# A change to a kernel

A Trainium2 kernel in Tile. Each change is traced through the code before it is run; then its result is given, and at the end why.

## The inputs

From the reference program:

~~~python
D_MODEL = 1024
BATCH = 1
SEQ = 256
DEPTH = 2
N_MIXERS = 2
N_EVEN = (DEPTH + 1) // 2
N_ODD = DEPTH // 2
ALPHA = (2.0 * DEPTH) ** 0.25
BETA_INIT = (8.0 * DEPTH) ** -0.25
LN_EPS = 1e-5
GDN_K_HEADS = 4
GDN_V_HEADS = 8
GDN_HEAD_K = 128
GDN_HEAD_V = 128
GDN_KDIM = GDN_K_HEADS * GDN_HEAD_K
GDN_VDIM = GDN_V_HEADS * GDN_HEAD_V
GDN_CONV = 4
GDN_CHUNK = 64
GDN_QKV = 2 * GDN_KDIM + GDN_VDIM
GDN_IN = GDN_QKV + GDN_VDIM + 2 * GDN_V_HEADS
GDN_EPS = 1e-6
SWA_Q_HEADS = 16
SWA_KV_HEADS = 2
SWA_GROUP = SWA_Q_HEADS // SWA_KV_HEADS
SWA_HEAD_DIM = 64
SWA_WINDOW = 128
SWA_BLOCK = 128
SWA_QDIM = SWA_Q_HEADS * SWA_HEAD_DIM
SWA_KVDIM = SWA_KV_HEADS * SWA_HEAD_DIM
SWA_IN = SWA_QDIM + 2 * SWA_KVDIM
REL_BUCKETS = 32
REL_MAX_DIST = 128
FFN_DIM = 2816
N_EXPERTS = 8
TOP_K = 2
EXPERT_DIM = 3584
kernel_name = 'hybrid_gdn_swa_moe_deepnorm'
~~~

The reference program's inputs, by name, type and shape:

~~~text
x: float32 [1, 256, 1024]
a_w_in: float32 [1, 1024, 3088]
a_conv_w: float32 [1, 4, 2048]
a_a_log: float32 [1, 8]
a_dt_bias: float32 [1, 8]
a_norm_w: float32 [1, 128]
a_w_out: float32 [1, 1024, 1024]
b_w_in: float32 [1, 1024, 1280]
b_b_in: float32 [1, 1280]
b_sinks: float32 [1, 16]
b_w_out: float32 [1, 1024, 1024]
rel_bias: float32 [32, 16]
ffn_w_gate: float32 [1, 1024, 2816]
ffn_w_up: float32 [1, 1024, 2816]
ffn_w_down: float32 [1, 2816, 1024]
moe_router: float32 [1, 1024, 8]
moe_w_gate: float32 [1, 8, 1024, 3584]
moe_w_up: float32 [1, 8, 1024, 3584]
moe_w_down: float32 [1, 8, 3584, 1024]
ln_g: float32 [2, 2, 1024]
ln_b: float32 [2, 2, 1024]
~~~

## The kernel

This version passes the check below. Parts that the changes do not touch are left out, as marked.

~~~python
import math
from contextlib import ExitStack
from itertools import chain, cycle
import concourse.bass as bass
import concourse.tile as tile
from concourse import mybir
from concourse._compat import with_exitstack
import concourse._compat as _compat
def _warn_once_fixed(msg, *args, **kwargs):
    pass
_compat.warn_once_per_call_stack = _warn_once_fixed
try:
# ... lines 13 to 22 left out
P = 128
D = 1024
T = 256
KC = D // P
# ... lines 27 to 30 left out
E = 8
NE = 8
# ... lines 33 to 39 left out
C_EX, C_SP, C_W = 896, 904, 906
SPARE = E * P
ROWS = SPARE + T
HALF = P // 2
PAD = 30
def constants():
    import numpy as np
    c = np.zeros((P, C_W + D), np.float32)
    i = np.arange(P)
    c[:, C_ID:C_ID + P] = np.eye(P)
    c[:, C_TRIU:C_TRIU + P] = i[:, None] <= i[None, :]
    c[:, C_TRIS:C_TRIS + P] = i[:, None] < i[None, :]
    c[:, C_IOTA:C_IOTA + P] = i[None, :]
    c[:, C_J:C_J + P] = np.eye(P)[:, ::-1]
    for n, b in enumerate((16, 32)):
        top = i[(i // b) % 2 == 0]
        c[:, C_MB + 64 * n:C_MB + 64 * (n + 1)] = i[:, None] // b == top[None, :] // b + 1
    c[:, C_EX:C_EX + E] = P * np.arange(E)[None, :]
    c[:, C_SP:C_SP + 2] = SPARE + i[:, None] + P * np.arange(2)[None, :]
    df = np.maximum(i, 1).astype(np.float32)
    large = 16 + (np.log(df / np.float32(16)) / np.float32(math.log(8.0)) * np.float32(16)).astype(np.int32)
    bucket = np.where(i < 16, i, np.minimum(large, 31))
    c[:32, C_OH:C_OH + P] = bucket[None, :] == np.arange(32)[:, None]
    return c
@with_exitstack
def kernel_body(ctx: ExitStack, tc: tile.TileContext, A, out):
    nc = tc.nc
    V, S, G, PE = nc.vector, nc.scalar, nc.gpsimd, nc.tensor
    small = ctx.enter_context(tc.tile_pool(name="small", bufs=2))
    small.tile([P, PAD], F32, name="pad", bufs=1)
    per = ctx.enter_context(tc.tile_pool(name="per", bufs=1))
    ps_pool = ctx.enter_context(tc.tile_pool(name="ps", bufs=1, space=bass.MemoryType.PSUM))
    ps_bufs = {"mm": 2, "tr": 2, "acc": 4}
    dram = ctx.enter_context(tc.tile_pool(name="dram", bufs=1, space=bass.MemoryType.DRAM))
    ring_a = ctx.enter_context(tc.tile_pool(name="ring_a", bufs=3))
    split = ctx.enter_context(tc.tile_pool(name="split", bufs=4))
    ident = per.tile([P, P], F32, name="ident")
    cst = per.tile([P, C_EX - P], F32, name="cst")
    def cs(c, n=P):
        return cst[:, c - P:c - P + n]
    triu, tris, iota, flip = cs(C_TRIU), cs(C_TRIS), cs(C_IOTA), cs(C_J)
    def bank(tag):
        return ps_pool.tile([P, 512], F32, name=tag, tag=tag, bufs=ps_bufs[tag])
    def mm(n=512):
        return bank("mm")[:, :n]
    def trb():
        return bank("tr")
    def accb():
        return bank("acc")
    def raw_in(pool, tag, **kw):
        return lambda: pool.tile([P, 2048], F32, name="raw", tag=tag, **kw)
    base = [raw_in(ring_a, "raw")] * 3
    raws = [cycle(base)]
    def more_ring(c, name, bufs, keep=()):
        pool = c.enter_context(tc.tile_pool(name=name, bufs=bufs))
        turns = base + [raw_in(pool, "raw")] * bufs + list(keep)
        def go():
            while True:
                turns.append(turns.pop(0))
                yield turns[-1]
        raws[0] = go()
        return turns
    quanta = [4]
    behind = [None]
    turn = [None]
    subs = []
    def unit(src, a, b, pieces=1):
        raw = next(raws[0])()
        n = a * b
        for c in range(pieces):
            w = slice(c * b // pieces, (c + 1) * b // pieces)
            nc.sync.dma_start(raw[:, :n].rearrange("p (a b) -> p a b", a=a)[:, :, w], src[:, :, w])
        hi = split.tile([P, 2048], F32R, name="hi", tag="hi")
        lo = split.tile([P, 2048], F32R, name="lo", tag="lo")
        nq = quanta[0]
        with ExitStack() as late:
            if behind[0] is not None:
                late.enter_context(tc.issue_after(behind[0].ins))
            for q in range(nq):
                c = slice(q * n // nq, (q + 1) * n // nq)
# ... lines 120 to 125 stand in the diff
            return [unit(v[:, 0:4, c0:c0 + n], 4, n), unit(v[:, 4:8, c0:c0 + n], 4, n)]
        return [unit(v[:, :, c0:c0 + n], 8, n)]
    def up(n=512):
        return accb()[:, :n]
    def mm3(ps, xh, xl, whs, first, last):
        n = len(whs)
        for k, (wh, _) in enumerate(whs):
            PE.matmul(ps, xh(k), wh, start=first and k == 0, stop=False)
            PE.matmul(ps, xl(k), wh, start=False, stop=False)
        for k, (_, wl) in enumerate(whs):
            PE.matmul(ps, xh(k), wl, start=False, stop=last and k == n - 1)
    def mm3_steps(ps, xh, xl, whs, first, last):
        n = len(whs)
        for k, (wh, _) in enumerate(whs):
            PE.matmul(ps, xh(k), wh, start=first and k == 0, stop=False)
            PE.matmul(ps, xl(k), wh, start=False, stop=False)
            yield
        for k, (_, wl) in enumerate(whs):
            turn[0] = PE.matmul(ps, xh(k), wl, start=False, stop=last and k == n - 1)
            if k % 2:
                yield
    def lin_steps(xT, us, ps, n, tb):
        per_u = KC // len(us)
        for u, (wh, wl) in enumerate(us):
            yield from mm3_steps(ps, lambda k: xT[0][:, u * per_u + k, tb * P:(tb + 1) * P],
                                 lambda k: xT[1][:, u * per_u + k, tb * P:(tb + 1) * P],
                                 [(wh[:, k, :], wl[:, k, :]) for k in range(per_u)],
                                 u == 0, u == len(us) - 1)
    def rows_steps(xT, us, ps, tb, u0, nu):
        for u, (wh, wl) in enumerate(us):
            for h in range(2):
                yield from mm3_steps(ps[h], lambda k: xT[0][:, 2 * (u0 + u) + k, tb * P:(tb + 1) * P],
                                     lambda k: xT[1][:, 2 * (u0 + u) + k, tb * P:(tb + 1) * P],
                                     [(wh[:, k, h * 512:(h + 1) * 512], wl[:, k, h * 512:(h + 1) * 512]) for k in range(2)],
                                     u0 + u == 0, u0 + u == nu - 1)
    def take(steps, n):
        for _ in range(n):
            if next(steps, 0) == 0:
                return
    def lin(xT, blocks, us, ps, order):
        for bi, tb in order:
            w, c0, n, bk = blocks[bi]
            if bi not in us:
                us[bi] = colunits(w, c0, n)
            if (bi, tb) not in ps:
                ps[bi, tb] = bk(n)
            per_u = KC // len(us[bi])
            for u, (wh, wl) in enumerate(us[bi]):
                mm3(ps[bi, tb], lambda k: xT[0][:, u * per_u + k, tb * P:(tb + 1) * P],
                    lambda k: xT[1][:, u * per_u + k, tb * P:(tb + 1) * P],
                    [(wh[:, k, :], wl[:, k, :]) for k in range(per_u)],
                    u == 0, u == len(us[bi]) - 1)
    def linear(xT, w, c0, n, bank=mm):
        us = colunits(w, c0, n)
        ps = [bank(n) for _ in range(2)]
        per_u = KC // len(us)
        for u, (wh, wl) in enumerate(us):
            for tb in range(2):
                mm3(ps[tb], lambda k: xT[0][:, u * per_u + k, tb * P:(tb + 1) * P],
                    lambda k: xT[1][:, u * per_u + k, tb * P:(tb + 1) * P],
                    [(wh[:, k, :], wl[:, k, :]) for k in range(per_u)],
                    u == 0, u == len(us) - 1)
        return ps
    def linear_rows(xT, w, nfc, done, tail, ahead=()):
        v = w.rearrange("(f p) n -> p f n", p=P)
        nu = nfc // 2
        ps = [[accb(), accb()] for _ in range(2)]
        def part(u, wts, tb):
            wh, wl = wts
            for h in range(2):
                mm3(ps[tb][h], lambda k: xT[0][:, 2 * u + k, tb * P:(tb + 1) * P],
                    lambda k: xT[1][:, 2 * u + k, tb * P:(tb + 1) * P],
                    [(wh[:, k, h * 512:(h + 1) * 512], wl[:, k, h * 512:(h + 1) * 512]) for k in range(2)],
                    u == 0, u == nu - 1)
        for u in range(nu - tail):
            wts = unit(v[:, 2 * u:2 * u + 2, :], 2, D)
            for tb in range(2):
                part(u, wts, tb)
        last = [unit(v[:, 2 * u:2 * u + 2, :], 2, D) for u in range(nu - tail, nu)]
        for tb in range(2):
            for n, wts in enumerate(last):
# ... lines 207 to 209 left out
            behind[0] = done(tb, ps[tb])
        ahead[1]()
    def split4(src, dst, tb, g):
# ... lines 213 to 216 left out
        hi = dst[0][:, 4 * g:4 * g + 4, tb * P:(tb + 1) * P]
        S.copy(hi, pv)
        V.tensor_sub(dst[1][:, 4 * g:4 * g + 4, tb * P:(tb + 1) * P], pv, hi.bitcast(F32))
# ... lines 220 to 222 left out
    def new_xT(name, t):
        return tuple(per.tile([P, KC, T], F32R, name=name + n, tag=t + n) for n in "hl")
# ... lines 225 to 227 left out
        V.tensor_scalar(t.bitcast(I32), a.bitcast(I32), 1, None, op0=OP.logical_shift_right)
# ... lines 229 to 238 left out
    def ln_params(n, queue=None):
        i, j = divmod(n, 2)
        gb = per.tile([P, 2, D], F32, name="lngb", tag="lngb")
        g, b = gb[:, 0], gb[:, 1]
        for t, w in ((g, "ln_g"), (b, "ln_b")):
            (queue or nc.sync).dma_start(t, A[w][i, j:j + 1, :].to_broadcast([P, D]))
        return g, b
    def layer_norm(xt, g, b):
# ... lines 247 to 255 left out
        for c in range(2):
            s = slice(c * 512, (c + 1) * 512)
            V.scalar_tensor_tensor(xt[:, s], xt[:, s], mv[:, 0:1], g[:, s], op0=OP.subtract, op1=OP.mult)
            last = V.scalar_tensor_tensor(xt[:, s], xt[:, s], rs, b[:, s], op0=OP.mult, op1=OP.add)
        return last
    def norm(lnp, name):
        def done(tb, ps):
            for h in range(2):
                s = slice(h * 512, (h + 1) * 512)
                V.scalar_tensor_tensor(x[tb][:, s], x[tb][:, s], ALPHA, ps[h], op0=OP.mult, op1=OP.add)
            last = layer_norm(x[tb], *lnp)
            return last
        return done
    def norm_and_split(lnp, dst, name):
        def done(tb, ps):
            last = norm(lnp, name)(tb, ps)
            splitT(x[tb], dst, tb)
            return last
        return done
    nc.scalar.dma_start(ident, A["consts"][:, 0:P])
    for tb in range(2):
        for h in range(2):
            nc.sync.dma_start(x[tb][:, h * 512:(h + 1) * 512], A["x"][0, tb * P:(tb + 1) * P, h * 512:(h + 1) * 512])
    gctx = ctx.enter_context(ExitStack())
    xT = new_xT("x0T", "A")
    for tb in range(2):
        splitT(x[tb], xT, tb)
    gp = gctx.enter_context(tc.tile_pool(name="gdn", bufs=1))
    tokp = gctx.enter_context(tc.tile_pool(name="tok", bufs=3))
    w_in = A["a_w_in"][0]
    def project(c0):
        ps = linear(xT, w_in, c0, 512)
        tk = tokp.tile([P, 2, 512], F32, name="tk", tag="tk", bufs=1)
        for tb in range(2):
            S.copy(tk[:, tb, :], ps[tb])
        return tk
    bar = tokp.tile([P, KC, 16], F32, name="bar", tag="db", bufs=2)
# ... lines 293 to 306 left out
    for tb in range(2):
# ... lines 308 to 310 left out
    bah = tokp.tile([P, KC, 16], F32R, name="bah", tag="es", bufs=2)
    bal = tokp.tile([P, KC, 16], F32R, name="bal", tag="es", bufs=2)
    S.copy(bah, bar)
    V.tensor_sub(bal, bar, bah.bitcast(F32))
    pba = accb()
    for n, (w_, x_) in enumerate(((bah, 0), (bah, 1), (bal, 0))):
        for k in range(KC):
            PE.matmul(pba[:16, :T], w_[:, k, :], xT[x_][:, k, :], start=n == 0 and k == 0, stop=n == 2 and k == KC - 1)
# ... lines 319 to 321 left out
    for tb in range(2):
# ... lines 323 to 345 left out
    S.activation(beta, beta, AF.Exp, scale=-1.0)
# ... lines 347 to 360 left out
    for tb in range(2):
# ... lines 362 to 369 left out
    for tb in range(2):
# ... lines 371 to 384 left out
    V.tensor_scalar(beta, beta, 1.0, None, op0=OP.add)
    V.reciprocal(beta, beta)
    def conv(tk, c0, dst):
        for pr in range(2):
# ... lines 389 to 393 left out
            for c in range(2):
                ch = c0 + 2 * pr + c
# ... lines 396 to 421 left out
    for tb in range(2):
        for q4 in range(2):
# ... lines 424 to 426 left out
            S.copy(EdT[:, tb, 4 * q4:4 * q4 + 4, :].rearrange("p h t -> p (h t)"), p)
# ... lines 428 to 439 left out
    for tb in range(2):
# ... lines 441 to 444 left out
    for tb in range(2):
        nc.sync.dma_start(A16[64 * tb:64 * tb + 64], blocks(dA, tb))
    for tb in range(2):
        for q4 in range(2):
# ... lines 449 to 451 left out
            S.copy(Up[:, tb, 4 * q4:4 * q4 + 4, :].rearrange("p h t -> p (h t)"), p)
# ... lines 453 to 458 left out
    for tb in range(2):
        nc.sync.dma_start(blocks(dD, tb), D16[64 * tb:64 * tb + 64])
    for tb in range(2):
# ... lines 462 to 470 left out
    def vhalf(half):
        tk = project(1024 + 512 * half)
        vT = tokp.tile([P, 4, T], F32, name="vT", tag="vT", bufs=1)
        conv(tk, 8 + 4 * half, lambda c: vT[:, c, :])
        for tb in range(2):
# ... lines 476 to 478 left out
            h0 = 4 * half
# ... lines 480 to 491 left out
    for tb in range(2):
# ... lines 493 to 499 left out
    def z_steps(half):
        us = colunits(w_in, 2048 + 512 * half, 512)
        ps = [mm() for _ in range(2)]
        for tb in range(2):
            yield from lin_steps(xT, us, ps[tb], 512, tb)
            zz = zs[:, tb, 4 * half:4 * half + 4, :]
# ... lines 506 to 517 left out
    def level(n, b, q):
# ... lines 519 to 523 left out
        if b < 64:
# ... lines 525 to 532 left out
            S.copy(db.rearrange("p h t -> p (h t)"), pt_)
# ... lines 534 to 538 left out
        else:
# ... lines 540 to 545 left out
            S.copy(qv(TT, q), pt_.rearrange("p (h t) -> p h t", h=4))
# ... lines 547 to 552 left out
    before = None
    for n, b in enumerate((16, 32, 64)):
        for q in quads:
            lv = level(n, b, q)
            next(lv)
            take(fill, ZN[0])
            if before is not None:
                next(before, None)
                take(fill, ZN[1])
            before = lv
    next(before, None)
# ... lines 564 to 575 left out
    def apply_T(tb, g4):
        pv = accb()
        for n, h in enumerate(h4(g4)):
            PE.matmul(pv[:, n * P:(n + 1) * P], TT[:, tb, h, :], ru[:, tb, h, :], start=True, stop=True)
        S.copy(vt[:, tb, 4 * g4:4 * g4 + 4, :], pv.rearrange("p (h t) -> p h t", h=4))
    def state(g4):
        pv = accb()
        for n, h in enumerate(h4(g4)):
            PE.matmul(pv[:, n * P:(n + 1) * P], kdec[:, h, :], vt[:, 0, h, :], start=True, stop=True)
        S.copy(S1[:, 4 * g4:4 * g4 + 4, :], pv.rearrange("p (h t) -> p h t", h=4))
# ... lines 586 to 596 left out
    def outputs(tb, g4):
        pv = accb()
        for n, h in enumerate(h4(g4)):
# ... lines 600 to 615 left out
        V.tensor_scalar(ms, ms, GDN_EPS, None, op0=OP.add)
# ... lines 617 to 640 left out
    lnp = ln_params(0)
# ... lines 642 to 644 left out
    us = {}
    def get(bi, *spec):
        def load():
            us[bi] = colunits(*spec)
        return load
    linear_rows(oTt, A["a_w_out"][0], KC, norm_and_split(lnp, xT, "x1"), 2, (get(0, fwg, 0, 512), get(1, fwu, 0, 512)))
    lnp = ln_params(1)
    H = 16
    with ExitStack() as fctx:
        more_ring(fctx, "ring_f", 2)
        fp = fctx.enter_context(tc.tile_pool(name="ffn", bufs=2))
        NF = FFN // P
        hT = tuple(fp.tile([P, NF, T], F32R, name=n, bufs=1) for n in ("hTh", "hTl"))
# ... lines 658 to 666 left out
        def hidden(pg, pu, tb, c0, n):
            f0, nf = c0 // P, n // P
            s = fp.tile([P, 512], F32, name="sg", tag="sg")
            S.activation(s[:, :n], pg, AF.Silu)
            V.tensor_mul(s[:, :n], s[:, :n], pu)
# ... lines 672 to 675 left out
            hi = hT[0][:, f0:f0 + nf, tb * P:(tb + 1) * P]
            with tc.issue_after(S.copy(hi, pv).ins):
# ... lines 678 to 680 left out
            V.tensor_sub(hT[1][:, f0:f0 + nf, tb * P:(tb + 1) * P], pv, hi.bitcast(F32))
        head = [(fwg, 0, 512, mm), (fwu, 0, 512, up)]
        ps = {}
        for tb in range(2):
            lin(xT, head, us, ps, [(0, tb), (1, tb)])
            hidden(ps[0, tb], ps[1, tb], tb, 0, 512)
        c0 = 512
        while c0 < FFN:
            n = min(512, FFN - c0)
            pg = linear(xT, fwg, c0, n)
            pu = linear(xT, fwu, c0, n, up)
            for tb in range(2):
                hidden(pg[tb], pu[tb], tb, c0, n)
            c0 += n
        xT = new_xT("x2T", "A")
        w_in = A["b_w_in"][0]
        us = {}
        linear_rows(hT, A["ffn_w_down"][0], NF, norm_and_split(lnp, xT, "x2"), 2,
                    (get(0, w_in, 1024, 256), get(1, w_in, 0, 512)))
    lnp = ln_params(2)
    rt = ctx.enter_context(tc.tile_pool(name="route", bufs=1))
    rw = rt.tile([P, KC, E], F32, name="rw")
    if "moe_router" in A:
        nc.gpsimd.dma_start(rw, A["moe_router"][0].rearrange("(k p) e -> p k e", p=P))
    with ExitStack() as actx:
        raws[0] = cycle(base)
        early = actx.enter_context(tc.tile_pool(name="att_in", bufs=1))
        ap_ = actx.enter_context(tc.tile_pool(name="att", bufs=1))
# ... lines 709 to 718 left out
        def kv_heads(pkv, tb):
# ... lines 720 to 729 left out
            S.copy(kT[:, :, (1 - tb) * P:(2 - tb) * P], p[:, :T].rearrange("p (k t) -> p k t", k=2))
            V.tensor_copy(vt[:, 1 - tb, :], p[:, T:T + P])
        def q_heads(pq, blk, tb):
# ... lines 733 to 737 left out
            S.copy(qT[:, 4 * blk:4 * blk + 4, tb * P:(tb + 1) * P], p.rearrange("p (c t) -> p c t", c=4))
# ... lines 739 to 741 left out
        def proj(bi, tb):
            p = mm(256) if bi == 0 else up()
            yield from lin_steps(xT, us[bi], p, 256 if bi == 0 else 512, tb)
# ... lines 745 to 751 left out
        def load_wo(n):
            for _ in range(n):
                u = len(wos)
                wos.append(unit(wo[:, 2 * u:2 * u + 2, :], 2, D))
# ... lines 756 to 762 left out
        class Unit:
            def __init__(self, g, u, s):
# ... lines 765 to 767 left out
                self.hs = slice(self.hl[0], self.hl[-1] + 1, 2)
                self.hg = slice(8 * g.gk + self.hl[0], 8 * g.gk + self.hl[-1] + 1, 2)
            def scores(self):
                g, s, hs, hg = self.g, self.s, self.hs, self.hg
                pss = mm()
                for n, h in enumerate(self.hl):
# ... lines 774 to 781 left out
                for n, h in enumerate(self.hl):
                    S.activation(sc[:, n], sc[:, n], AF.Exp, bias=g.mn[:, h:h + 1], scale=-1.0,
                                 accum_out=g.den[:, h:h + 1])
            def turn(self):
# ... lines 786 to 791 left out
                (S.copy if self.s == 0 else V.tensor_copy)(self.pt, p.rearrange("p (n t) -> p n t", n=4))
            def values(self):
                g = self.g
                if g.po is None:
                    g.po = accb()
                for n, h in enumerate(self.hl):
# ... lines 798 to 803 left out
        class Group:
# ... lines 805 to 811 left out
            def finish(self):
                hg = slice(8 * self.gk, 8 * self.gk + 8)
# ... lines 814 to 851 left out
        us[2] = colunits(w_in, 512, 512)
# ... lines 853 to 864 left out
    x3T = per.tile([P, KC, T], F32, name="x3T", tag="Ah")
    onesP = rt.tile([P, P], F32, name="onesP")
    G.memset(onesP, 1.0)
    before = rt.tile([P, E, E], F32, name="before")
    G.memset(before, 1.0)
    G.affine_select(before, before, [[1, E], [-1, E]], OP.is_gt, 0.0, base=0, channel_multiplier=0)
    sel, gate, pos, rank = (rt.tile([P, 2, E], F32, name=n) for n in ("sel", "gate", "pos", "rank"))
    def logits(tb):
        for g in range(2):
# ... lines 874 to 876 left out
            S.copy(x3T[:, 4 * g:4 * g + 4, tb * P:(tb + 1) * P], p.rearrange("p (c t) -> p c t", c=4))
        plg = mm(E)
        for k in range(KC):
            done = PE.matmul(plg, x3T[:, k, tb * P:(tb + 1) * P], rw[:, k, :], start=k == 0, stop=k == KC - 1)
        return plg, done
    def route(tb, plg, done):
# ... lines 883 to 887 left out
        V.tensor_tensor(eq_, lo_, le, op=OP.is_equal)
        V.tensor_tensor(gt_, lo_, le, op=OP.is_gt)
# ... lines 890 to 894 left out
        with tc.issue_after(done.ins):
# ... lines 896 to 902 left out
    def gates(tb, lg):
        mx1 = rt.tile([P, 1], F32, name="mx%d" % tb)
        V.tensor_reduce(mx1, lg, axis=AX.X, op=OP.max)
        gs = gate[:, tb]
        V.tensor_scalar(gs, lg, mx1, None, op0=OP.subtract)
# ... lines 908 to 910 left out
        V.tensor_reduce(gden, gs, axis=AX.X, op=OP.add)
        V.reciprocal(gden, gden)
        V.tensor_scalar(gs, gs, gden, None, op0=OP.mult)
    norm(lnp, "x3")(0, pso[0])
    for _ in out_rows(1, 0, 4):
        pass
    with tc.issue_after(turn[0].ins):
        lg0 = logits(0)
    with tc.issue_after(norm(lnp, "x3")(1, pso[1]).ins):
        lg1 = logits(1)
        lgs = [route(0, *lg0), route(1, *lg1)]
    wg_, wu_, wd_ = A["moe_w_gate"][0], A["moe_w_up"][0], A["moe_w_down"][0]
# ... lines 923 to 929 left out
    def places():
# ... lines 931 to 934 left out
        G.tensor_scalar(val, pos, float(P), None, op0=OP.is_ge)
# ... lines 936 to 938 left out
        for j in range(2):
            G.tensor_scalar(one, rank, float(j), None, op0=OP.is_equal)
            for src, dst in ((row, key), (gate, gat2)):
# ... lines 942 to 945 left out
        return bass.IndirectOffsetOnAxis(ap=keyi[:, j, tb:tb + 1], axis=0)
    with ExitStack() as mctx:
        ylng = [raw_in(per, t) for t in ("Bh", "lngb")]
        turns = more_ring(mctx, "ring_m", 2, [raw_in(per, t) for t in ("Al", "Bl", "Ah")] + ylng)
        mp = mctx.enter_context(tc.tile_pool(name="moe", bufs=2))
        Pe = {}
        xr = {}
        def onehot(e, halves=False):
            Pe[e] = mp.tile([P, 2, P], F32, name="Pe", tag="Pe", bufs=1)
            with ExitStack() as late:
                if e:
                    late.enter_context(tc.issue_after(subs[-1].ins))
                for tb in range(2):
                    placed = V.tensor_scalar(Pe[e][:, tb, :], iota, pos[:, tb, e:e + 1], sel[:, tb, e:e + 1],
                                             op0=OP.is_equal, op1=OP.mult)
                if halves:
                    p2 = rt.tile([P, 2], F32, name="p2")
                    V.tensor_scalar(p2[:, 0:1], cnts[:, e:e + 1], float(HALF), float(T), op0=OP.is_gt, op1=OP.mult)
                    V.tensor_scalar(p2, pos[:, :, e], p2[:, 0:1], float(HALF), op0=OP.add, op1=OP.add)
                    half = mp.tile([P, P], F32, name="half", tag="low")
                    for tb in range(2):
                        V.tensor_scalar(half[:, :P], iota, p2[:, tb:tb + 1], sel[:, tb, e:e + 1],
                                        op0=OP.is_equal, op1=OP.mult)
                        V.tensor_add(Pe[e][:, tb, :], Pe[e][:, tb, :], half[:, :P])
            return placed
        def packed(both, p, hi):
            v = both.rearrange("p (k l c) -> p k l c", l=2, c=HALF)
            p, hi = (t.rearrange("p (k c) -> p k c", c=P)[:, :, :HALF] for t in (p, hi))
            S.copy(v[:, :, 0], p)
            V.tensor_sub(v[:, :, 1], p, hi.bitcast(F32))
        def fetch(e):
            xr[e] = per.tile([P, D], F32, name="xr", tag="x0")
            nc.gpsimd.dma_start(xr[e], xs[e * P:(e + 1) * P])
        def gather(e):
            xg = mp.tile([P, 2, KC, P], F32R, name="xg", tag="xg")
            xp[e] = mp.tile([P, KC * P], F32R, name="xp", tag="xp") if e else None
            pg = [accb() if e == 0 else None for _ in range(2)]
            def pick(k, tb):
                PE.matmul(pg[k // 4][:, (k % 4) * P:(k % 4 + 1) * P], x[tb][:, k * P:(k + 1) * P], Pe[e][:, tb, :],
                          start=tb == 0 and k % 4 == 0, stop=tb == 1 and k % 4 == 3)
            if e == 0:
                for k in range(KC):
                    pick(k, 0)
            for g in range(2):
                p = pg[g] if e == 0 else trb()
                for k in range(4 * g, 4 * g + 4):
                    if e == 0:
                        pick(k, 1)
                    else:
                        PE.transpose(p[:, k % 4 * P:(k % 4 + 1) * P], xr[e][:, k * P:(k + 1) * P], ident)
                hi, lo = (xg[:, n, 4 * g:4 * g + 4, :].rearrange("p a c -> p (a c)") for n in range(2))
                S.copy(hi, p)
                V.tensor_sub(lo, p, hi.bitcast(F32))
                if e:
                    packed(xp[e][:, 512 * g:512 * (g + 1)], p, hi)
            return xg
        xg, xp = {}, {}
        placed = onehot(0)
        xg[0] = gather(0)
        pcn = trb()
        for tb in range(2):
            PE.matmul(pcn[:, :E], onesP, sel[:, tb, :], start=tb == 0, stop=tb == 1)
        V.tensor_reduce(cnt, pcn[:, :E], axis=AX.X, op=OP.max)
        V.tensor_copy(cnti, cnt[0:1, :])
        cnts = rt.tile([P, E], F32, name="cnts")
        V.tensor_copy(cnts, pcn[:, :E])
        cntsi = rt.tile([1, E], I32, name="cntsi")
        V.tensor_copy(cntsi, cnts[0:1, :])
        fold = mp.tile([P, P], F32R, name="fold", bufs=1)
        G.memset(fold.bitcast(F32), 0.0)
        S.copy(fold[:, :HALF], ident[:, HALF:])
        with tc.issue_after(placed.ins):
            for tb in range(2):
                gates(tb, lgs[tb])
            places()
        for j in range(2):
            for tb in range(2):
                nc.gpsimd.indirect_dma_start(out=xs[:, :], out_offset=at(j, tb), in_=x[tb][:, :], in_offset=None)
        for tb in range(2):
            nc.gpsimd.dma_start(x3d[tb * P:(tb + 1) * P], x[tb])
# ... lines 1026 to 1032 stand in the diff
            if e not in flags:
                flags[e] = nc.values_load(cntsi[0:1, e:e + 1], engines=(mybir.EngineType.PE,), min_val=0, max_val=T)
            with tc.If(flags[e] > HALF) as c:
                heavy()
            with c.Else():
                light()
        def addlow(ps, low):
            PE.matmul(ps, fold, low, start=False, stop=True, skip_group_check=True)
        def low(ps):
            t = mp.tile([P, 512], F32R, name="low", tag="low")
            S.copy(t, ps)
            return t
        def mm2(ps, x, k0, ws, first, last):
            n = len(ws[0])
            for i, w in enumerate(ws[0] + ws[1]):
                PE.matmul(ps, x[:, (k0 + i % n) * P:(k0 + i % n + 1) * P], w, start=first and i == 0, stop=last and i == 2 * n - 1)
        def gateup(e, us, p, then=lambda: None):
            x = xg[e].rearrange("p l k c -> p l (k c)")
            def heavy():
                for u, (wh, wl) in enumerate(us):
                    mm3(p, lambda k: x[:, 0, (4 * u + k) * P:(4 * u + k + 1) * P],
                        lambda k: x[:, 1, (4 * u + k) * P:(4 * u + k + 1) * P],
                        [(wh[:, k, :], wl[:, k, :]) for k in range(4)], u == 0, u == 1)
            def light():
                for u, ws in enumerate(us):
                    mm2(p, xp[e], 4 * u, [[w[:, k, :] for k in range(4)] for w in ws], u == 0, u == 1)
                then()
            arms(e, heavy, light)
        def down(e, b, hT, us, then=lambda: None):
            if b == 0:
                acc[e] = [accb() for _ in range(2)]
            def heavy():
                for u, (wh, wl) in enumerate(us):
                    for h in range(2):
                        mm3(acc[e][h], lambda k: hT[0][:, 0, (2 * u + k) * P:(2 * u + k + 1) * P],
                            lambda k: hT[0][:, 1, (2 * u + k) * P:(2 * u + k + 1) * P],
                            [(wh[:, k, h * 512:(h + 1) * 512], wl[:, k, h * 512:(h + 1) * 512]) for k in range(2)],
                            b == 0 and u == 0, b == NB - 1 and u == 1)
            def light():
                for u, ws in enumerate(us):
                    for h in range(2):
                        mm2(acc[e][h], hT[1], 2 * u, [[w[:, k, h * 512:(h + 1) * 512] for k in range(2)] for w in ws],
                            b == 0 and u == 0, b == NB - 1 and u == 1)
                then()
            arms(e, heavy, light)
        def turned(s, e):
            p = trb()
            for f in range(4):
                PE.transpose(p[:, f * P:(f + 1) * P], s[:, f * P:(f + 1) * P], ident)
            hT = mp.tile([P, 2, 512], F32R, name="hT", tag="hT")
            hp = mp.tile([P, 512], F32R, name="hp", tag="hp") if e else None
            S.copy(hT[:, 0], p)
            V.tensor_sub(hT[:, 1], p, hT[:, 0].bitcast(F32))
            if e:
                packed(hp, p, hT[:, 0])
            return hT, hp
        def keep(e):
            yt = per.tile([P, D], F32, name="yt", tag="x1")
            lows = [low(a) for a in acc[e]]
            yield
            if e:
                arms(e, lambda: None, lambda: [addlow(acc[e][h], lows[h]) for h in range(2)])
            for h in range(2):
                S.copy(yt[:, h * 512:(h + 1) * 512], acc[e][h])
            nc.gpsimd.dma_start(ys_[e * P:(e + 1) * P], yt)
        def finish(e):
            PT = mp.tile([P, T], F32R, name="PT", bufs=1)
            p = trb()
            for tb in range(2):
                PE.transpose(p[:, tb * P:(tb + 1) * P], Pe[e][:, tb, :], ident)
            S.copy(PT, p[:, :T])
            for h in range(2):
                yh = mp.tile([P, 512], F32R, name="yh", tag="msg")
                yl = mp.tile([P, 512], F32R, name="yl", tag="low")
                S.copy(yh, acc[e][h])
                V.tensor_sub(yl, acc[e][h], yh.bitcast(F32))
                for tb in range(2):
                    p = trb()
                    PE.matmul(p, PT[:, tb * P:(tb + 1) * P], yh, start=True, stop=False)
                    PE.matmul(p, PT[:, tb * P:(tb + 1) * P], yl, start=False, stop=True)
                    ys = y[tb][:, h * 512:(h + 1) * 512]
                    V.scalar_tensor_tensor(ys, p, gate[:, tb, e:e + 1], ys, op0=OP.mult, op1=OP.add)
        def collect(j, tb):
            yt = per.tile([P, D], F32, name="yt", tag="x%d" % tb)
# ... lines 1117 to 1201 stand in the diff
        with tc.For_i(0, E, 1) as ei, ExitStack() as octx:
            op_ = octx.enter_context(tc.tile_pool(name="over", bufs=1))
            pse = op_.tile([P, 3, 2], F32, name="pse")
            for n, t in enumerate((pos, sel, gate)):
                V.tensor_copy(pse[:, n, :], t[:, :, bass.ds(ei, 1)].rearrange("p t e -> p (t e)"))
            V.tensor_scalar(pse[:, 0, :], pse[:, 0, :], -float(P), None, op0=OP.add)
            P2 = op_.tile([P, 2, P], F32, name="P2")
            for tb in range(2):
                V.tensor_scalar(P2[:, tb, :], iota, pse[:, 0, tb:tb + 1], pse[:, 1, tb:tb + 1],
                                op0=OP.is_equal, op1=OP.mult)
            xo = [op_.tile([P, D], F32, name="xo%d" % tb) for tb in range(2)]
            for tb in range(2):
                nc.sync.dma_start(xo[tb], x3d[tb * P:(tb + 1) * P])
            xg2 = op_.tile([P, KC, P], F32, name="xg2")
            for k4 in range(2):
                p = trb()
                for kk in range(4):
                    k = 4 * k4 + kk
                    for tb in range(2):
                        PE.matmul(p[:, kk * P:(kk + 1) * P], xo[tb][:, k * P:(k + 1) * P], P2[:, tb, :],
                                  start=tb == 0, stop=tb == 1)
                S.copy(xg2[:, 4 * k4:4 * k4 + 4, :].rearrange("p a c -> p (a c)"), p)
            ya = [accb() for _ in range(2)]
            for b in range(NB):
                ps = []
                for n, w in enumerate((wg_, wu_)):
                    wt = op_.tile([P, KC, 512], F32, name="wt", tag="wt", bufs=2)
                    nc.sync.dma_start(wt, w[bass.ds(ei, 1)].rearrange("e (k p) n -> p (e k) n", p=P)[:, :, 512 * b:512 * (b + 1)])
                    p = mm()
                    for k in range(KC):
                        PE.matmul(p, xg2[:, k, :], wt[:, k, :], start=k == 0, stop=k == KC - 1)
                    ps.append(p)
                s_ = op_.tile([P, 512], F32, name="os", tag="os", bufs=2)
                S.activation(s_, ps[0], AF.Silu)
                V.tensor_mul(s_, s_, ps[1])
                p = trb()
                for f in range(4):
                    PE.transpose(p[:, f * P:(f + 1) * P], s_[:, f * P:(f + 1) * P], ident)
                h2 = op_.tile([P, 512], F32, name="h2", tag="h2", bufs=2)
                S.copy(h2, p)
                wt = op_.tile([P, 4, D], F32, name="wt2", tag="wt", bufs=2)
                nc.sync.dma_start(wt, wd_[bass.ds(ei, 1)].rearrange("e (k p) n -> p (e k) n", p=P)[:, 4 * b:4 * b + 4, :])
                for h in range(2):
                    for f in range(4):
                        PE.matmul(ya[h], h2[:, f * P:(f + 1) * P], wt[:, f, h * 512:(h + 1) * 512],
                                  start=b == 0 and f == 0, stop=b == NB - 1 and f == 3)
            p = trb()
            for tb in range(2):
                PE.transpose(p[:, tb * P:(tb + 1) * P], P2[:, tb, :], ident)
            PT2 = op_.tile([P, T], F32, name="PT2")
            S.copy(PT2, p[:, :T])
            y2 = op_.tile([P, D], F32, name="y2")
            for h in range(2):
                S.copy(y2[:, h * 512:(h + 1) * 512], ya[h])
                for tb in range(2):
                    p = trb()
                    PE.matmul(p, PT2[:, tb * P:(tb + 1) * P], y2[:, h * 512:(h + 1) * 512], start=True, stop=True)
                    ys = y[tb][:, h * 512:(h + 1) * 512]
                    V.scalar_tensor_tensor(ys, p, pse[:, 2, tb:tb + 1], ys, op0=OP.mult, op1=OP.add)
    g, b = lnp
    mv = small.tile([P, 2, 2], F32, name="fin_mv")
    for tb in range(2):
        st = small.tile([P, 2, 6], F32, name="ln_st")
        for h in range(2):
            V.bn_stats(st[:, h, :], y[tb][:, h * 512:(h + 1) * 512])
        V.bn_aggr(mv[:, tb, :], st)
    ve, rs = (small.tile([P, 2], F32, name="fin_" + n) for n in ("ve", "rs"))
    V.tensor_scalar(ve, mv[:, :, 1], LN_EPS, None, op0=OP.add)
    rsqrt(rs, ve, [P, 2])
    for i in range(4):
        tb, s = i // 2, slice(i % 2 * 512, (i % 2 + 1) * 512)
        ys = y[tb][:, s]
        V.scalar_tensor_tensor(ys, ys, mv[:, tb, 0:1], g[:, s], op0=OP.subtract, op1=OP.mult)
        V.scalar_tensor_tensor(ys, ys, rs[:, tb:tb + 1], b[:, s], op0=OP.mult, op1=OP.add)
        (nc.sync if i % 2 else nc.scalar).dma_start(out[0, tb * P:(tb + 1) * P, s], ys)
_INS = ["x", "a_w_in", "a_conv_w", "a_a_log", "a_dt_bias", "a_norm_w", "a_w_out", "b_w_in", "b_b_in", "b_sinks",
        "b_w_out", "rel_bias", "ffn_w_gate", "ffn_w_up", "ffn_w_down", "moe_router", "moe_w_gate", "moe_w_up",
        "moe_w_down", "ln_g", "ln_b"]
def kernel(**inputs):
    import numpy as _np
# ... lines 1282 to 1285 left out
    for name in _INS + ["consts"]:
        a = constants() if name == "consts" else _np.ascontiguousarray(inputs[name])
        arrays["in_%s_dram" % name] = a
        A[name] = nc.dram_tensor("in_%s_dram" % name, a.shape, mybir.dt.from_np(a.dtype), kind="ExternalInput").ap()
# ... lines 1290 to 1294 left out
~~~

## The check

Each version is built for the chip and then run in the instruction-level simulator with its race detector on. The run must end, and the outputs must be finite and agree with the reference within bounds. A version can fail by a data race, a semaphore race, a deadlock, NaN or inf, wrong values, a read of memory that it has not written, or a refusal by the build. The simulator fills memory that was never written with NaN and refuses most reads of bytes that still belong to an earlier tile. Tile gives a tile its slot at its first write; tiles of one tag take their slots in the order in which the code first writes them, while other ready work may be reordered; a deadlock over slots is found when the kernel is built. The race detector takes semaphore waits and drains, with what follows from them, as order. Queue order serves between TensorE's matmuls and transposes, except in the row-tile case below; on another engine it does not order a compute instruction's write after an earlier compute instruction's read, whatever the distance. It also counts as data races, when nothing orders them, two engines on one PSUM bank and 32-partition quadrant, reads included; two matmuls from different row tiles of one tiling mode into one bank and quadrant; and two Pool instructions in which different Q7 cores both read or both write the same 16 partitions, the cores being counted from each operand's start partition. A wait on an engine's compute instruction covers its earlier compute instructions. Most reads of SBUF or PSUM bytes last written under another tensor's name are refused, padding included.

## Change 1, to the kernel above

~~~diff
--- before.py
+++ after.py
@@ -120,6 +120,31 @@
                 S.copy(hi[:, c], raw[:, c])
                 subs.append(V.tensor_sub(lo[:, c], raw[:, c], hi[:, c].bitcast(F32)))
         return (hi[:, :n].rearrange("p (a b) -> p a b", a=a), lo[:, :n].rearrange("p (a b) -> p a b", a=a))
+    def wide(w, c0):
+        out = []
+        for k in range(0, KC, 2):
+            raw = next(raws[0])().rearrange("p (a b) -> p a b", a=2)
+            nc.sync.dma_start(raw, w.rearrange("(k p) n -> p k n", p=P)[:, k:k + 2, c0:c0 + 1024])
+            out.append(raw)
+        return out
+    def halves(tiles, half):
+        us = []
+        for u in range(2):
+            hi = split.tile([P, 2048], F32R, name="hi", tag="hi")
+            lo = split.tile([P, 2048], F32R, name="lo", tag="lo")
+            ws = [t.rearrange("p (a b) -> p a b", a=4) for t in (hi, lo)]
+            with ExitStack() as late:
+                if behind[0] is not None:
+                    late.enter_context(tc.issue_after(behind[0].ins))
+                nq = quanta[0]
+                for q in range(nq):
+                    a = slice(4 * q // nq, 4 * (q + 1) // nq)
+                    raw = tiles[2 * u + 2 * q // nq][:, :, 512 * half:512 * (half + 1)]
+                    raw = raw[:, 4 * q // nq % 2:4 * q // nq % 2 + 4 // nq]
+                    S.copy(ws[0][:, a], raw)
+                    subs.append(V.tensor_sub(ws[1][:, a], raw, ws[0][:, a].bitcast(F32)))
+            us.append(tuple(ws))
+        return us
     def colunits(w, c0, n):
         v = w.rearrange("(k p) n -> p k n", p=P)
         if n == 512:
@@ -1026,7 +1051,6 @@
         NB = EF // 512
         acc, flags = {}, {}
         y = []
-        quanta[0] = 2
         def arms(e, heavy, light):
             if e == 0:
                 return heavy()
@@ -1117,85 +1141,96 @@
             nc.gpsimd.indirect_dma_start(out=yt[:, :], out_offset=None, in_=ys_[:, :], in_offset=at(j, tb))
             yield
             V.scalar_tensor_tensor(y[tb], yt, gat2[:, j, tb:tb + 1], y[tb], op0=OP.mult, op1=OP.add)
-        stages = []
+        stages, before_ = [], []
         for e in range(NE):
-            for b in range(NB):
-                stages += [("gate", e, b), ("up", e, b)]
-                if (e, b) != (0, 0):
-                    stages.append(("down",) + ((e, b - 1) if b else (e - 1, NB - 1)))
-        stages.append(("down", NE - 1, NB - 1))
+            for bs in ((0, 1), (2, 3), (4, 5), (6,)):
+                stages += [(what, e, b) for what in ("gate", "up") for b in bs]
+                stages += [("down",) + d for d in before_]
+                stages.append(("held", e, bs[-1]))
+                before_ = [(e, b) for b in bs]
+        stages += [("down",) + d for d in before_]
         def loads(what, e, b):
             if what == "down":
                 behind[0] = None
                 v = wd_[e].rearrange("(f p) n -> p f n", p=P)
                 return [unit(v[:, 4 * b + 2 * u:4 * b + 2 * u + 2, :], 2, D) for u in range(2)]
-            behind[0] = placed if e == 0 and (b == 1 or (b == 0 and what == "up")) else None
-            return colunits((wg_ if what == "gate" else wu_)[e], 512 * b, 512)
-        hT, held, late, pg, pu, lg_, lu_, s_, kept = {}, None, [], None, None, None, None, None, None
-        ready = {0: loads(*stages[0])}
-        for n, (what, e, b) in enumerate(stages):
-            if n + 1 < len(stages):
-                ready[n + 1] = loads(*stages[n + 1])
-            us = ready.pop(n)
+            w = (wg_ if what == "gate" else wu_)[e]
+            behind[0] = placed if (e, b) == (0, 1) or (e, b, what) == (0, 0, "up") else None
+            if b == NB - 1:
+                return colunits(w, 512 * b, 512)
+            if b % 2 == 0:
+                wides[what] = wide(w, 512 * b)
+            return halves(wides[what], b % 2)
+        work = [s for s in stages if s[0] != "held"]
+        nexts = iter(work[1:])
+        wides, hT, held, mine, late, kept = {}, {}, [], {}, [], None
+        ready = {work[0]: loads(*work[0])}
+        def turn_one():
+            e, b, s = held.pop(0)
+            hT[e, b] = turned(s, e)
+        for what, e, b in stages:
+            if what != "held":
+                nxt = next(nexts, None)
+                if (e, b, what) == (0, 3, "gate"):
+                    quanta[0] = 2
+                if nxt:
+                    ready[nxt] = loads(*nxt)
+                us = ready.pop((what, e, b))
             if what == "gate":
                 pg = mm()
                 gateup(e, us, pg)
-                if held is not None:
-                    hT[held[:2]] = turned(held[2], held[0])
-                    held = None
-                if e:
-                    lg_ = low(pg)
-                if kept is not None and (e, b) == (kept[0] + 1, 1):
+                if held:
+                    turn_one()
+                mine[b] = [pg, low(pg) if e else None]
+                if kept is not None and (e, b) == (kept[0] + 1, 2):
                     next(kept[1], None)
                     kept = None
             elif what == "up":
                 pu = up()
+                pg, lg_ = mine[b]
                 gateup(e, us, pu, lambda: addlow(pg, lg_))
+                if held:
+                    turn_one()
                 s_ = mp.tile([P, 512], F32, name="msg", tag="msg")
                 S.activation(s_, pg, AF.Silu)
-                if e:
-                    lu_ = low(pu)
-                if (e, b) == (0, 0):
-                    V.tensor_mul(s_, s_, pu)
-                    held = (e, b, s_)
+                mine[b] = [pu, low(pu) if e else None, s_]
                 if b == 1 and e + 1 < NE:
                     fetch(e + 1)
                 if b == 3 and e + 1 < NE:
                     xg[e + 1] = gather(e + 1)
-            else:
-                last = n + 1 == len(stages)
-                now = stages[n - 1][1]
-                if last:
-                    hT[held[:2]] = turned(held[2], held[0])
-                down(e, b, hT.pop((e, b)), us, (lambda: addlow(pu, lu_)) if now == e and not last else lambda: None)
-                if last:
-                    break
-                if now != e:
-                    arms(now, lambda: None, lambda: addlow(pu, lu_))
-                V.tensor_mul(s_, s_, pu)
-                held = stages[n - 1][1:] + (s_,)
-                if b == NB - 1:
-                    kept = (e, keep(e))
-                    next(kept[1])
-                if (now, b) == (NE - 2, 5):
+            elif what == "held":
+                for b in sorted(mine):
+                    pu, lu_, s_ = mine.pop(b)
+                    if e:
+                        arms(e, lambda: None, lambda: addlow(pu, lu_))
+                    V.tensor_mul(s_, s_, pu)
+                    held.append((e, b, s_))
+                if (e, b) == (NE - 1, NB - 1):
+                    turn_one()
+                if (e, b) == (NE - 2, NB - 1):
                     turns.remove(ylng[0])
                     yy = per.tile([P, 2, D], F32, name="y", tag="Bh")
                     for tb in range(2):
                         y.append(yy[:, tb])
                         nc.gpsimd.dma_start(y[tb], x3d[tb * P:(tb + 1) * P])
                         G.tensor_scalar(y[tb], y[tb], ALPHA, None, op0=OP.mult)
-                if (now, b) == (NE - 1, 1):
-                    turns.remove(ylng[1])
-                    lnp = ln_params(3, nc.gpsimd)
-                if now == NE - 1 and b in (1, 3, 5):
+                if e == NE - 1 and b < NB - 1:
                     with tc.issue_after(subs[-1].ins):
                         for c in late:
                             next(c, None)
                     late = [collect(b // 2, tb) for tb in range(2)] if b < 5 else []
                     for c in late:
                         next(c)
-                if (now, b) == (NE - 1, 4):
-                    onehot(now, True)
+                if (e, b) == (NE - 1, 1):
+                    turns.remove(ylng[1])
+                    lnp = ln_params(3, nc.gpsimd)
+                if (e, b) == (NE - 1, 5):
+                    onehot(e, True)
+            else:
+                down(e, b, hT.pop((e, b)), us)
+                if b == NB - 1 and e < NE - 1:
+                    kept = (e, keep(e))
+                    next(kept[1])
         finish(NE - 1)
     cv = nc.values_load(cnti[0:1, 0:1], min_val=0, max_val=T)
     with tc.If(cv > P):
~~~

### Trace

1. Hunks in order.
   - Hunk 1 adds `wide` (four raw tiles viewed [128, 2, 1024], one DMA each) and `halves` (two `hi`/`lo` pairs of tag `hi`/`lo`).
   - Hunk 2 removes `quanta[0] = 2` from before the loop. Hunk 3 sets it at stage (0, 3, gate) instead.
   - Hunk 3 regroups the stages as (0,1), (2,3), (4,5), (6): gates, ups, the previous group's downs, then a `held` stage. It touches banks `mm` (2), `acc` (4), `tr`, tags `msg`, `low`, `hT`, `hp`, the ring turns, the tags `Bh` and `lngb`, and the DRAM tiles `ys_` and `x3d`. It also moves `keep`, `collect`, the `y` load and `ln_params(3)`.

2. Indices of `halves`. With `nq` 4, trip q uses `a` = q:q+1, tile `2*u + (2*q)//4`, and inner rows q%2 to q%2+1. For u=1, q=3 that is tile 3, row 1, so k = 7. With `nq` 2, q=1 gives `a` = 2:4, tile 2u+1, rows 0:2. Columns are `512*half`. Every k lands on `ws[:, k]` of unit k//4, which is what `gateup` reads with `4*u + k`. The shapes are [128, 1 or 2, 512] on both sides, F32 to F32R copies as in `unit`.

3. Do the wide raws outlive the ring? One `wide` takes four turns of ten. The gate's odd half is taken one work item later, before the up's `wide` is created. At most four must be held together, and each later raw waits on reads that stand earlier in the code. With two turns removed there are still eight.

4. `mm` and `acc` banks. Gates 0 and 1 fill both `mm` banks; each is released by `S.activation(s_, pg, AF.Silu)` in its up, before gate 2. For `acc`, at the boundary `acc[e-1]` (2) plus pu0 and pu1 make 4. pu0 and pu1 go free at the `held` multiply. `acc[e-1]` is copied out when `kept` resumes at gate (e, 2), before `down(e, 0)` asks for two banks beside pu2 and pu3. That is again 4.

5. `held` and `hT`. After `held` (e,1) the list has two entries, turned at gates 2 and 3. After (e,5), gate 6 turns 4 and up 6 turns 5. After (e,6), gate (e+1,0) turns 6. For the last expert, `turn_one()` in `held` turns (7,6). Each `hT.pop((e, b))` finds its key, with two `hT` slots in use at most. `msg` holds s0 and s1, the first freed at the next group's gate before s2 is written.

6. `low`, two slots. Gates 0 and 1 of expert e+1 take both; the ups replace them with low(pu0) and low(pu1). Then `down(e, 6)` runs `keep`, whose `lows` need two slots, while `arms(e, lambda: None, lambda: addlow(pu, lu_))` stands later, in `held`. Is that a cycle? The late `addlow` needs pu, lu_, `fold` and the flag register, none of which depends on `keep`'s lows. It is therefore ready work that can go ahead of the blocked ScalarE copy. Once it has run, both slots are free. Next, low(pg2) waits for `keep`'s own `addlow`, which needs only `acc[e]`, `lows`, `fold` and the flag register. That chain also has no return edge, so no deadlock is shown.

7. `yy` in `Bh` at `held` (6,6). The loads for gate (7,0) are already issued, and a raw in `Bh` may still await its last read. That read does not depend on `y`; the DMA into `yy` simply waits. `lngb` at `held` (7,1) is the same: its raw is finished by the up (7,1) split.

8. `keep` against `collect`, through `ys_`. `keep(e)` writes `nc.gpsimd.dma_start(ys_[e * P:(e + 1) * P], yt)` only after its `yield`. The resumption is now `if kept is not None and (e, b) == (kept[0] + 1, 2)`. For expert 6 the first half runs in stage down (6,6), which stands after up (7,1); the second half runs in gate (7,2).
   `collect` is now created in `held` when `e == NE - 1 and b < NB - 1`, first at b = 1. Its first `next(c)` issues `indirect_dma_start(out=yt..., in_=ys_[:, :], in_offset=at(j, tb))`. The order of stages for expert 7 is:
   - gates 0, 1; ups 0, 1
   - down (6,6), which starts `keep(6)`
   - `held` (7,1), which issues `collect(0, 0)` and `collect(0, 1)`
   - gate (7,2), which writes `ys_[768:896]`
   
   The gather of j = 0 thus stands before the write of expert 6's rows.

9. Did the old order close this? There, `keep(6)` resumed at gate (7,1), and the first collect stood in the down (7,1) stage, after gate (7,2). The write came first and Tile made the gather wait. Now the dependence is write-after-read: Tile orders the gather before the store. Nothing is unordered, so this is no data race. The gather simply reads rows 768 to 895 before their only printed store.

10. Does j = 0 name any row of expert 6? The comparisons `is_gt` and `is_equal` make `rank` look like the count of experts with a greater logit, with `before`, which keeps 1 where the first index exceeds the second, for equal ones; the lines that form it are left out. At even routing over 8 experts that is about 32 of the 256 tokens. Some token almost surely gathers such a row.

11. What do those rows hold? The allocation and any clearing of `ys_` are in lines left out. The printed stores to `ys_` are those of `keep` alone. If the rows were never written, the gather reads NaN. If a left-out line cleared them, expert 6's share would be missing and the values would be finite but wrong.

12. Remaining places. `collect(1, tb)` at `held` (7,3) stands after gate (7,2), so it is sound. `onehot(7, True)` at `held` (7,5) precedes `finish`. `y` is loaded at (6,6), before the accumulations in `late`. `behind[0]` covers up (0,0) and both of (0,1).

13. Weighing. The slot chains of steps 4 to 7 resolve. The early gather of step 8 is fixed by code order on every schedule. The likeliest form is NaN read from rows of `ys_` that no store has reached, ending in the output. Finite wrong values are second, and a refusal of the read as unwritten is third.

Verdict before the run: it produces NaN or inf (chance of passing: 5 in 100).

### Result

The version produced NaN or inf.

~~~text
NonfiniteError: ys_968 has 5120 nan elements, 3.90625% of the runs that the gather moves
~~~

## Trying a fix

Step 8 found this fault: 5120 elements are five rows of 1024, and 3.90625% is 5 of the 128 rows one gather moves from `ys_`. A repair must store expert 6's rows before `collect(0, 0)`. Resuming `kept` there leaves the other experts' order alone.

~~~diff
--- before.py
+++ after.py
@@ -1216,4 +1216,7 @@
                         G.tensor_scalar(y[tb], y[tb], ALPHA, None, op0=OP.mult)
                 if e == NE - 1 and b < NB - 1:
+                    if kept is not None:
+                        next(kept[1], None)
+                        kept = None
                     with tc.issue_after(subs[-1].ins):
                         for c in late:
~~~

The store to `ys_[768:896]` now stands before both gathers of j = 0, so Tile makes them wait for it. The resumed `arms` still follows the `addlow` calls of `held` (7,1) that free the `low` slots, and `yt` in `x1` is stored before `collect(0, 1)` takes that slot. Gate (7,2) then finds `kept` empty. The remaining risk is a fault later in expert 7 or the final norm, which the first run may not have reached. Chance of passing: 77 in 100.

The patched version passed the check.

The pass confirms that storing expert 6's rows before `collect(0, 0)` ends the NaN; the patched version was not run on a chip. It cures the fault. The lines that form `rank` are left out, but the only store to `ys_` that the patch moves is that of expert 6's rows, so the pass also shows those rows to be the source. Given up for expert 7 is gate (7,2)'s place ahead of `keep(6)`'s `addlow`. Creating the collects after gate (7,2) is another place to mend.

## Why change 1 failed

Tile keeps code order for dependences, so a gather that stands before a store is a legitimate earlier read, and the store waits for it. Before the change `keep(6)` resumed at gate (7,1), ahead of the first `collect` in down (7,1), which protected these rows. By the code's order a chip would also gather those rows before expert 6's results arrive and lose that share (not run).

The trace in hindsight. The verdict before the run was right. Step 8 decided it, and step 9 holds in saying why this is no data race. Step 2 has a slip of notation: `ws[:, k]` of unit k//4 should read `ws[:, k % 4]`.

Step 11 left open whether a left-out line clears `ys_`; the NaN elements settle that the rows gathered were not all filled. The run stopped at the gather, before the path to `out` could show.

The patched version keeps the slot chains of steps 4 to 7, except that expert 6's `keep` now ends in `held` (7,1), before gate (7,2) asks for a `low` slot. Its pass settles those doubts in the simulator for the chains as patched.

To carry over. When a change moves stores or reads of a buffer in the code, check that each store whose data a read needs still stands in the code before that read; Tile will order a read placed too early as a legitimate earlier read.
